# Two-part network: gated FFNs, mixed attention, Hyena branch, modulated MLP layers

A Trainium2 kernel in Tile, and a series of changes to it. Each change is traced through the code, then its result is given.

The kernel runs two layers of `ffn`, `mixer` and `ffn` on `x`, then `second`, which runs `even`, `mlp`, `odd` and a last `mlp` steered by modulation vectors. TensorE accumulates in the PSUM pools `acc` and `tp`; most weights arrive as `wraw` tiles and, except in `ada` and `compress`, are used as `whi` and `wlo` pairs. Small jobs such as the steps of `ada` sit in `self.fill`, are run a few at a time by `tick`, and are finished by `drain_fill`. `ada(i, grp)` sums 16 weight loads into one PSUM tile, adds the bias tile `adab`, and stores 2048 columns of the DRAM tile `self.mods[i]`, which `mod_columns` and `mod_row` read back. Tracked tile accesses and slot releases order the engines.

## The inputs

The reference program's inputs, by name, type and shape:

~~~text
x: float32 [1, 256, 1024]
rel_bias: float32 [32, 12]
ffn1_norm: float32 [2, 1024]
ffn1_w_gate: float32 [2, 1024, 2816]
ffn1_w_up: float32 [2, 1024, 2816]
ffn1_w_down: float32 [2, 2816, 1024]
mix_norm: float32 [2, 1024]
w_in: float32 [2, 1024, 5656]
nsa_q_norm: float32 [2, 64]
nsa_k_norm: float32 [2, 64]
nsa_cmp_pos: float32 [2, 32, 64]
nsa_cmp_k_w1: float32 [2, 2048, 256]
nsa_cmp_k_w2: float32 [2, 256, 64]
nsa_cmp_v_w1: float32 [2, 2048, 256]
nsa_cmp_v_w2: float32 [2, 256, 64]
swa_q_norm: float32 [2, 64]
swa_k_norm: float32 [2, 64]
swa_sinks: float32 [2, 4]
w_up_nsa: float32 [2, 512, 1024]
w_up_sb: float32 [2, 256, 1024]
w_up_swa: float32 [2, 256, 1024]
w_out: float32 [2, 1024, 1024]
ffn2_norm: float32 [2, 1024]
ffn2_w_gate: float32 [2, 1024, 2816]
ffn2_w_up: float32 [2, 1024, 2816]
ffn2_w_down: float32 [2, 2816, 1024]
c_2: float32 [1, 1024]
ctx_2: float32 [1, 256, 1024]
c_ctx_2: float32 [1024]
ada_w_2: float32 [2, 1024, 6144]
ada_b_2: float32 [2, 6144]
norm_mix_g_2: float32 [2, 1024]
norm_mlp_g_2: float32 [2, 1024]
mlp_w1_2: float32 [2, 1024, 4096]
mlp_w2_2: float32 [2, 4096, 1024]
ev_w_in_2: float32 [1, 1024, 2304]
ev_w_out_2: float32 [1, 1024, 1024]
hy_conv_w_2: float32 [1, 3, 1536]
hy_conv_b_2: float32 [1, 1536]
hy_w1_2: float32 [1, 33, 64]
hy_b1_2: float32 [1, 64]
hy_w2_2: float32 [1, 64, 64]
hy_b2_2: float32 [1, 64]
hy_w3_2: float32 [1, 64, 1024]
hy_freq_2: float32 [1, 64]
hy_decay_2: float32 [1, 2, 512]
hy_bias_2: float32 [1, 512]
attn_sink_2: float32 [1, 8]
od_w_in_2: float32 [1, 1024, 8192]
od_w_out_2: float32 [1, 2048, 1024]
ret_log_rate_2: float32 [1, 2, 4]
final_g_2: float32 [1024]
~~~

## The kernel

This version passes the check below. Parts that the changes do not touch are left out, as marked.

~~~python
import math
from contextlib import ExitStack
import numpy as np
import concourse.bacc as bacc
import concourse.bass as bass
import concourse.tile as tile
from concourse import mybir
from concourse.bass_utils import run_bass_kernel_spmd
F32 = mybir.dt.float32
F32R = mybir.dt.float32r
AF = mybir.ActivationFunctionType
ALU = mybir.AluOpType
AX = mybir.AxisListType
PS = bass.MemoryType.PSUM
DRAM = bass.MemoryType.DRAM
D = 1024
S = 256
F1 = 2816
F2 = 4096
NEG = -1e30
EPS = 1e-6
L = 256
HALF = (slice(0, 64), slice(64, 128))
NAT = 5
HY = 14
T1, T2, T3 = 50, 56, 36
FFN_MORE = dict(wraw=3, whi=1, wlo=1)
MIX_MORE = dict(whi=1, wlo=1)
# ... lines 29 to 78 left out
class Net:
    def __init__(self, ctx, nc, tc, a):
        self.nc, self.tc, self.a, self.ctx = nc, tc, a, ctx
        pool = lambda n, b, **k: ctx.enter_context(tc.tile_pool(name=n, bufs=b, **k))
# ... lines 83 to 90 left out
    def load_to(self, pool, src, shape, name, eng=None, **k):
        t = pool.tile(shape, F32, name=name, **k)
        (eng or self.nc.sync).dma_start(t, src)
        return t
    def load_const(self, name):
        src = self.a["c_" + name]
        t = self.const.tile(list(src.shape), F32, name="k_" + name)
        self.nc.gpsimd.dma_start(t, src)
        return t
    def setup(self):
# ... lines 101 to 104 left out
        self.x = self.act.tile([128, 2, D], F32, name="x")
        xs = a["x"].rearrange("b (t p) d -> p (b t) d", p=128)
        nc.sync.dma_start(self.x[:, :, 0:512], xs[:, :, 0:512])
        self.ident = self.const.tile([128, 128], F32, name="k_ident")
        nc.scalar.dma_start(self.ident, a["c_ident"])
        v0 = self.act.tile([16, 128], F32, name="v0")
        nc.scalar.dma_start(v0, a["ffn1_norm"].rearrange("l (k d) -> (l k) d", d=128))
        nc.sync.dma_start(self.x[:, :, 512:1024], xs[:, :, 512:1024])
        ps = self.tp.tile([128, 16], F32, name="tp")
        nc.tensor.transpose(ps, v0, self.ident[:16, :16])
        self.v0 = self.const.tile([128, 16], F32, name="v0T")
        nc.vector.tensor_copy(self.v0, ps)
        self.mhalf = self.const.tile([128, 32], F32, name="mhalf")
        nc.vector.memset(self.mhalf, -0.5)
        self.ones = self.const.tile([128, 128], F32, name="ones")
        nc.vector.memset(self.ones, 1.0)
    def setup_loads(self):
        nc, a = self.nc, self.a
        ld = nc.gpsimd.dma_start
        va = self.act.tile([128, 128], F32, name="junk", bufs=2)
        nc.vector.memset(va, 0.0)
        r = 0
        self.vrow = {}
        for n in ("mix_norm", "ffn2_norm", "norm_mix_g_2", "norm_mlp_g_2"):
            ld(va[r:r + 16], a[n].rearrange("l (k d) -> (l k) d", d=128))
            self.vrow[n] = r
            r += 16
        for n in ("nsa_q_norm", "nsa_k_norm", "swa_q_norm", "swa_k_norm"):
            for j in range(2):
                ld(va[r:r + 2, j * 64:j * 64 + 64], a[n])
            self.vrow[n] = r
            r += 2
        ld(va[r:r + 12], a["hy_conv_b_2"].rearrange("l (k d) -> (l k) d", d=128))
        self.vrow["conv_b"] = r
        r += 12
        ld(va[r:r + 4], a["hy_bias_2"].rearrange("l (k d) -> (l k) d", d=128))
        self.vrow["hy_bias"] = r
        vb = self.act.tile([128, 128], F32, name="junk", bufs=2)
        nc.vector.memset(vb, 0.0)
        ld(vb[0:36], a["hy_conv_w_2"].rearrange("l t (k d) -> (l t k) d", d=128))
        ld(vb[36:68], a["nsa_cmp_pos"].rearrange("l (j p) d -> (l j) (p d)", p=2))
        ld(vb[68:69, 0:64], a["hy_b1_2"])
        ld(vb[69:70, 0:64], a["hy_b2_2"])
        ld(vb[70:71, 0:64], a["hy_freq_2"])
        ld(vb[71:79], a["c_2"].rearrange("l (k d) -> (l k) d", d=128))
        ld(vb[79:87], a["c_ctx_2"].rearrange("(k d) -> k d", d=128))
        self.raw_rows = va, vb
        self.tri = self.load_const("tri")
        self.sbneg = self.load_const("sbneg")
        self.rowvalid = self.load_const("rowvalid")
        self.pick = self.load_const("pick")
    def setup_rest(self):
        nc = self.nc
        va, vb = self.raw_rows
        ps = self.tp.tile([128, 2, 128], F32, name="tp")
        nc.tensor.transpose(ps[:, 0], va, self.ident)
        nc.tensor.transpose(ps[:, 1], vb, self.ident)
        self.va = self.const.tile([128, 128], F32, name="vaT")
        self.vb = self.const.tile([128, 128], F32, name="vbT")
        nc.vector.tensor_copy(self.va, ps[:, 0])
        nc.vector.tensor_copy(self.vb, ps[:, 1])
        self.mixer_consts()
        self.bias_strips()
        self.ada_setup()
    def background(self, steps, tiles=1, wait=0):
        self.fill, self.rate = steps, len(steps) / tiles
        self.credit = -wait * self.rate
    def tick(self):
        self.credit += self.rate
        while self.fill and self.credit >= 1.0:
            self.credit -= 1.0
            self.fill.pop(0)()
    def drain_fill(self):
        while self.fill:
            self.fill.pop(0)()
    def gain(self, name, l):
        if name == "ffn1_norm":
            return self.v0[:, 8 * l:8 * l + 8]
        r = self.vrow[name] + 8 * l
        return self.va[:, r:r + 8]
    def wtile(self, name, shape):
        own = {"wraw": 4, "whi": 3, "wlo": 3}[name]
        more = self.more.get(name, 0)
        i = self.turn[name] = (self.turn.get(name, -1) + 1) % (own + more)
        pool, bufs = (self.wp, own) if i < own else (self.more_pool, more)
        return pool.tile(shape, F32 if name == "wraw" else F32R, name=name, bufs=bufs)
    def more_weights(self, pool=None, **k):
        self.more_pool, self.more, self.turn = pool, k, {}
# ... lines 193 to 206 left out
    def tiles(self, src, nk, c0, cn):
        step = 2 if cn > 256 else 4
        return [(k0, min(step, nk - k0)) for k0 in range(0, nk, step)]
    def gemm(self, lhs, nk, src, c0, cn, nt, k_base=0, mid=None, done=None, skew=(False, False)):
        nc = self.nc
        out = [self.acc.tile([128, 512], F32, name="acc") for _ in range(nt)]
# ... lines 213 to 242 left out
    def gemm_t(self, hT, nk, src, c0, cn, tok, skew=False):
        nc = self.nc
        nt = tok.stop - tok.start
        out = [self.acc.tile([128, 512], F32, name="acc")[:, :nt] for _ in range(cn // 128)]
# ... lines 247 to 275 left out
    def rstd(self, ss, n, inv_n, out=None):
        nc = self.nc
        ms = self.sm.tile([128, 32], F32, name="ms")
        nc.vector.tensor_scalar(ms[:, :n], ss, inv_n, EPS, op0=ALU.mult, op1=ALU.add)
        r = out if out is not None else self.sm.tile([128, 32], F32, name="rs")
        nc.gpsimd.tensor_tensor(r[:, :n], ms[:, :n], self.mhalf[:, :n], op=ALU.pow)
        return r
    def row_stats(self, x, ss, h, nt=2):
        nc = self.nc
        for t in range(nt):
            junk = self.act.tile([128, 512], F32, name="junk", bufs=2)
            nc.scalar.activation(junk, x[:, t, h * 512:h * 512 + 512], AF.Square, accum_out=ss[:, t, h:h + 1])
    def row_rstd(self, ss, nt=2):
        s2 = self.sm.tile([128, 4], F32, name="s2")
        self.nc.vector.tensor_add(s2[:, :nt], ss[:, :nt, 0], ss[:, :nt, 1])
        return self.rstd(s2[:, :nt], nt, 1.0 / D)
    def split_T(self, x, h, w, hi, lo):
        nc = self.nc
        for kp in (2 * h, 2 * h + 1):
            ps = self.tp.tile([128, 2, 256], F32, name="tp")
# ... lines 296 to 309 left out
    def prep(self, x, w):
        h = self.hp.tile([128, 2, 8, 256], F32R, name="hA")
        hi, lo = h[:, 0], h[:, 1]
        ss = self.sm.tile([128, 4, 2], F32, name="ss")
        def half(h):
            self.split_T(x, h, w, hi, lo)
            self.row_stats(x, ss, h)
        def finish():
            lhs = lambda kt, t: (hi[:, kt, t * 128:t * 128 + 128], lo[:, kt, t * 128:t * 128 + 128])
            return lhs, self.row_rstd(ss)
        return half, finish
    def prep_mod(self, x, m, tok, kind, xA):
        nc = self.nc
        ss = self.sm.tile([128, 4, 2], F32, name="ss")
        def half(h):
            for kp in (2 * h, 2 * h + 1):
                ps = self.tp.tile([128, 2, 256], F32, name="tp")
                for j in range(2):
                    kt = 2 * kp + j
                    for t in range(2):
                        nc.tensor.transpose(ps[:, j, t * 128:t * 128 + 128], x[:, t, kt * 128:kt * 128 + 128], self.ident)
                    nc.scalar.activation(xA[:, kt], ps[:, j], AF.Copy, scale=m[:, tok, kind + 1, kt:kt + 1])
            self.row_stats(x, ss, h)
        rb = self.act.tile([128, 1, 256], F32, name="rb", bufs=2)
        def scales():
            r = self.row_rstd(ss)
            dg = self.act.tile([128, 2, 128], F32, name="junk", bufs=2)
            ps = self.tp.tile([128, 2, 128], F32, name="tp")
            for t in range(2):
                nc.vector.tensor_scalar(dg[:, t], self.ident, r[:, t:t + 1], None, op0=ALU.mult)
                nc.tensor.matmul(ps[:, t], self.ones, dg[:, t], start=True, stop=True)
            nc.scalar.copy(rb[:, 0], ps.rearrange("p t k -> p (t k)"))
        def part(hi, lo, cols, kp):
            ks = slice(2 * kp, 2 * kp + 2)
            nc.vector.tensor_mul(xA[:, ks], xA[:, ks], rb.to_broadcast([128, 2, 256]))
            for kt in (2 * kp, 2 * kp + 1):
                sh = m[:, tok, kind, kt:kt + 1]
                nc.scalar.activation(hi[:, kt, cols], xA[:, kt], AF.Identity, bias=sh)
                nc.vector.scalar_tensor_tensor(lo[:, kt, cols], xA[:, kt], sh, hi[:, kt, cols].bitcast(F32),
                                               op0=ALU.add, op1=ALU.subtract)
        def finish(hi, lo, col0, run=True):
            steps = [scales] + [lambda kp=kp: part(hi, lo, slice(col0, col0 + 256), kp) for kp in range(4)]
            if not run:
                return steps
            for f in steps:
                f()
        return half, finish
    def residual(self, x, lhs, nk, src, f, nxt=None):
        nc = self.nc
        for h in range(2):
            def done(t, acc):
                xs = x[:, t, h * 512:h * 512 + 512]
                nc.vector.scalar_tensor_tensor(xs, acc, f, xs, op0=ALU.mult, op1=ALU.add)
            self.gemm(lhs, nk, src, h * 512, 512, 2, done=done, mid=(lambda: nxt[0](0)) if nxt and h == 1 else None)
        if nxt:
            nxt[0](1)
    def ffn(self, x, pre, wg, wu, wd, nxt, hook):
        nc, tc = self.nc, self.tc
        lhs, r = pre[1]()
        with tc.tile_pool(name="ffn", bufs=2) as fp, tc.tile_pool(name="fa", bufs=1) as self.ffp:
            self.more_weights(fp, **FFN_MORE)
            ahi = fp.tile([128, 22, 256], F32R, name="ahi", bufs=1)
            alo = fp.tile([128, 22, 256], F32R, name="alo", bufs=1)
            for c0 in range(0, F1, 512):
                cn = min(512, F1 - c0)
                nb = cn // 128
                g = self.gemm(lhs, 8, wg, c0, cn, 2)
                u = self.gemm(lhs, 8, wu, c0, cn, 2)
                for t in range(2):
                    sg = fp.tile([128, 512], F32, name="sg")
                    nc.scalar.activation(sg[:, :cn], g[t][:, :cn], AF.Silu, scale=r[:, t:t + 1])
                    av = fp.tile([128, 512], F32, name="av")
                    nc.vector.scalar_tensor_tensor(av[:, :cn], u[t][:, :cn], r[:, t:t + 1], sg[:, :cn],
                                                   op0=ALU.mult, op1=ALU.mult)
                    ps = self.tp.tile([128, 4, 128], F32, name="tp")
                    for b in range(nb):
                        nc.tensor.transpose(ps[:, b], av[:, b * 128:b * 128 + 128], self.ident)
                    sl = (slice(None), slice(c0 // 128, c0 // 128 + nb), slice(t * 128, t * 128 + 128))
                    nc.scalar.copy(ahi[sl], ps[:, :nb])
                    nc.vector.tensor_sub(alo[sl], ps[:, :nb], ahi[sl].bitcast(F32))
                if hook:
                    hook(c0 // 512)
            nxt = nxt() if nxt else None
            self.residual(x, lambda kt, t: (ahi[:, kt, t * 128:t * 128 + 128], alo[:, kt, t * 128:t * 128 + 128]),
                          22, wd, 0.5, nxt)
            self.drain_fill()
            self.more_weights()
        return nxt
    def bias_strips(self):
        nc, a = self.nc, self.a
        self.bscratch = self.dram.tile([128, 12 * 384], F32, name="bscratch")
        once = self.dram.tile([12, 384], F32, name="bonce")
        with self.tc.tile_pool(name="bs", bufs=1) as bp:
            oh = bp.tile([32, 384], F32, name="oh")
            nc.sync.dma_start(oh, a["c_onehot"])
            rm = bp.tile([12, 384], F32, name="rm")
            nc.sync.dma_start(rm, a["c_rmask"])
            rb = bp.tile([32, 12], F32, name="rb")
            nc.sync.dma_start(rb, a["rel_bias"])
            ps = self.tp.tile([128, 512], F32, name="tp")
            nc.tensor.matmul(ps[:12, :384], rb, oh, start=True, stop=True)
            row = bp.tile([12, 384], F32, name="brow")
# ... lines 412 to 414 left out
    def strip(self, pool, h0):
        t = pool.tile([128, 4, 256], F32, name="strip", bufs=2)
        b = self.bscratch
        self.nc.sync.dma_start(t, bass.AP(tensor=b.tensor, offset=b.offset + h0 * 384 + 127,
                                          ap=[[12 * 384 - 1, 128], [384, 4], [1, 256]]))
        return t
    def head_stats(self, mp, src, n, r):
        nc = self.nc
        ss = self.sm.tile([128, 2, 8], F32, name="hs")
        for t in range(2):
            sq = self.act.tile([128, 8, 64], F32, name="junk", bufs=2)
            nc.scalar.activation(sq[:, :n], src[:, t].rearrange("p (h d) -> p h d", d=64), AF.Square)
            nc.vector.tensor_reduce(ss[:, t, :n], sq[:, :n], axis=AX.X, op=ALU.add)
        ms = self.sm.tile([128, 2, 8], F32, name="hm")
# ... lines 429 to 431 left out
    def nat(self, mp, w, c0, cn, lhs, r, name):
        nc = self.nc
        acc = self.gemm(lhs, 8, w, c0, cn, 2)
        o = mp.tile([128, 2, 512], F32, name="nat", bufs=NAT)
# ... lines 436 to 438 left out
    def normed_q(self, mp, src, n, gain, name):
        nc = self.nc
        r = self.sm.tile([128, 2, 8], F32, name="hr")
# ... lines 442 to 444 left out
        qT = mp.tile([128, n // 2, 256], F32, name=name, bufs=1)
        for i in range(0, n // 2, 2):
            ps = self.tp.tile([128, 2, 256], F32, name="tp")
# ... lines 448 to 453 left out
    def normed_k(self, mp, src, name):
        nc = self.nc
        r = self.sm.tile([128, 2, 8], F32, name="hr")
        self.head_stats(mp, src, 2, r[:, :, :2])
        kd = mp.tile([128, 2, 2, 2, 64], F32, name="kdup", bufs=1)
# ... lines 459 to 463 left out
    def put_halves(self, dst0, dst1, ps, gain):
        nc = self.nc
        nc.scalar.activation(dst0, ps[0:64], AF.Copy, scale=gain[0:64])
        nc.vector.tensor_scalar(dst1, ps[64:128], gain[64:128], None, op0=ALU.mult)
    def mixer_consts(self):
        nc = self.nc
        self.KC = self.b1.tile([128, 2, 2, 16], F32, name="KC")
        self.PC = self.b1.tile([128, 2, 4, 2, 16], F32, name="PC")
        for t in (self.KC, self.PC):
            nc.gpsimd.memset(t, 0.0)
    def mixer_tiles(self):
        K = self.hp.tile([128, 4096], F32, name="hB")
# ... lines 476 to 479 left out
    def new_hT(self):
        hi = self.hp.tile([128, 8, 512], F32R, name="hA")
        lo = self.hp.tile([128, 8, 512], F32R, name="hB")
        return hi, lo
    def compress(self, mp, kv1, l, out):
        nc, a = self.nc, self.a
        A = self.act.tile([128, 2, 2, 128], F32, name="junk", bufs=2)
        ide = self.ident.rearrange("p (i two) -> p two i", two=2)
        for kv in range(2):
            ps = self.tp.tile([128, 2, 2, 64], F32, name="tp")
# ... lines 490 to 495 left out
        B = mp.tile([128, 16, 2, 2, 16], F32, name="nat", bufs=NAT)
# ... lines 497 to 500 left out
        hp = self.tp.tile([128, 256], F32, name="tp")
        w2 = mp.tile([128, 2, 2, 64], F32, name="cw2", bufs=1)
# ... lines 503 to 513 left out
        def finish():
            hs = mp.tile([128, 256], F32, name="chs", bufs=1)
            nc.scalar.copy(hs, hp)
            pt = self.tp.tile([128, 2, 2, 32], F32, name="tp")
            for h in range(2):
                nc.tensor.matmul(pt[:, h].rearrange("p v n -> p (v n)"), hs[:, h * 128:h * 128 + 128], self.pick, start=True, stop=True)
            th = mp.tile([128, 2, 2, 32], F32, name="cth", bufs=1)
            nc.scalar.activation(th, pt, AF.Tanh, scale=0.5)
            hid = mp.tile([128, 2, 2, 32], F32, name="chid", bufs=1)
            nc.vector.scalar_tensor_tensor(hid, th, 1.0, pt, op0=ALU.add, op1=ALU.mult)
            po = self.tp.tile([32, 2, 64], F32, name="tp")
# ... lines 525 to 527 left out
            c = mp.tile([32, 2, 64], F32, name="cc", bufs=1)
            nc.scalar.activation(c, po, AF.Copy, scale=0.5)
            kc, vc = c[:, 0], c[:, 1]
            sq = mp.tile([32, 64], F32, name="csq", bufs=1)
            ss = self.sm.tile([128, 32], F32, name="css")
            nc.scalar.activation(sq, kc, AF.Square, accum_out=ss[:32, 0:1])
            ms = self.sm.tile([128, 32], F32, name="ms")
            nc.vector.tensor_scalar(ms[:32, :1], ss[:32, :1], 1.0 / 64, EPS, op0=ALU.mult, op1=ALU.add)
            r = self.sm.tile([128, 32], F32, name="rs")
            nc.gpsimd.tensor_tensor(r[:32, :1], ms[:32, :1], self.mhalf[:32, :1], op=ALU.pow)
            kd = mp.tile([32, 2, 64], F32, name="ckd", bufs=1)
            for j in range(2):
                nc.vector.tensor_scalar(kd[:, j], kc, r[:32, 0:1], None, op0=ALU.mult)
            ps = self.tp.tile([128, 2, 16], F32, name="tp")
# ... lines 542 to 546 left out
    def key_tiles(self, kd, dst, gain):
        nc = self.nc
        for g in range(2):
            ps = self.tp.tile([128, 2, 128], F32, name="tp")
# ... lines 551 to 557 left out
    def put_split(self, hi, lo, src):
        self.nc.scalar.copy(hi, src)
        self.nc.vector.tensor_sub(lo, src, hi.bitcast(F32))
    def nsa(self, mp, t, g, qT, strip, sc, vs, vw, vc, gates, yhi, ylo):
# ... lines 562 to 565 left out
        S = mp.tile([128, 4, 2, nk], F32, name="big", bufs=4)
        if t == 0:
            ps = [self.tp.tile([128, 2, 2, 128], F32, name="tp") for _ in HALF]
# ... lines 569 to 575 left out
        else:
            for pr in range(2):
                ps = [self.tp.tile([128, 2, 256], F32, name="tp") for _ in HALF]
# ... lines 579 to 584 left out
        psc = self.tp.tile([128, 2, 32], F32, name="tp")
        for pr in range(2):
            nc.tensor.matmul(psc[:, pr], qT[:, 2 * g + pr, tok], self.KC[:, g].rearrange("p h n -> p (h n)"), start=True, stop=True)
        C = mp.tile([128, 4, 16], F32, name="C", bufs=2)
        nc.vector.scalar_tensor_tensor(C, psc.rearrange("p a (h n) -> p (a h) n", n=16), 0.125, sc[:, t], op0=ALU.mult, op1=ALU.add)
        mx = self.sm.tile([128, 12], F32, name="mx")
        nc.vector.tensor_reduce(mx[:, 0:4], C, axis=AX.X, op=ALU.max)
        nc.vector.tensor_reduce(mx[:, 4:12].rearrange("p (h b) -> p h b", b=2), S, axis=AX.X, op=ALU.max)
        nm = self.sm.tile([128, 12], F32, name="nm")
        nc.vector.tensor_scalar(nm, mx, -1.0, None, op0=ALU.mult)
        sm = self.sm.tile([128, 12], F32, name="sme")
# ... lines 596 to 602 left out
        w = self.sm.tile([128, 12], F32, name="wsm")
# ... lines 604 to 613 left out
        PT = mp.tile([128, 2 * nb, 4, 128], F32, name="big", bufs=4)
        per = 4 // (2 * nb)
        for h0 in range(0, 4, per):
            ps = self.tp.tile([128, per, 2 * nb, 128], F32, name="tp")
# ... lines 618 to 626 left out
        psc = self.tp.tile([32, 4, 128], F32, name="tp")
        for hl in range(4):
            nc.tensor.transpose(psc[:, hl], pc[:, hl].rearrange("p g n -> p (g n)"), self.ident)
        pcT = mp.tile([32, 4, 128], F32, name="pcT", bufs=1)
        nc.scalar.copy(pcT, psc)
        y = self.tp.tile([128, 2, 128], F32, name="tp")
# ... lines 633 to 640 left out
    def stick(self, mp, skT, sv, yhi, ylo):
        nc = self.nc
        Z = mp.tile([128, 4, 384], F32, name="big", bufs=4)
        neg = self.sbneg[:, None, :].to_broadcast([128, 2, 128])
        pa = [self.tp.tile([128, 2, 256], F32, name="tp") for _ in HALF]
        pb = [self.tp.tile([128, 2, 128], F32, name="tp") for _ in HALF]
# ... lines 647 to 657 left out
        E = mp.tile([128, 4, 384], F32, name="big", bufs=4)
# ... lines 659 to 662 left out
        for pr in range(2):
            h = slice(2 * pr, 2 * pr + 2)
            ps = self.tp.tile([128, 2, 256], F32, name="tp")
# ... lines 666 to 668 left out
        ps = self.tp.tile([128, 4, 128], F32, name="tp")
# ... lines 670 to 672 left out
        y = self.tp.tile([128, 2, 256], F32, name="tp")
# ... lines 674 to 680 left out
    def swa(self, mp, t, wqT, strip, wv, sink, yhi, ylo):
# ... lines 682 to 685 left out
        S = mp.tile([128, 4, nk], F32, name="big", bufs=4)
        ps = [self.tp.tile([128, 2, nk], F32, name="tp") for _ in HALF]
# ... lines 688 to 695 left out
        PT = mp.tile([128, nb, 4, 128], F32, name="big", bufs=4)
        per = 4 // nb
        for h0 in range(0, 4, per):
            ps = self.tp.tile([128, per, nb, 128], F32, name="tp")
# ... lines 700 to 703 left out
        y = self.tp.tile([128, 2, 128], F32, name="tp")
# ... lines 705 to 710 left out
    def softmax_sink(self, S, rows, sink):
        nc = self.nc
        mx = self.sm.tile([128, 4], F32, name="smx")
        nc.vector.tensor_reduce(mx, S, axis=AX.X, op=ALU.max)
        nc.vector.tensor_tensor(mx, mx, sink, op=ALU.max)
        nm = self.sm.tile([128, 4], F32, name="snm")
        nc.vector.tensor_scalar(nm, mx, -1.0, None, op0=ALU.mult)
        sm = self.sm.tile([128, 4], F32, name="ssm")
        for h, row in enumerate(rows):
            nc.scalar.activation(row, row, AF.Exp, bias=nm[:, h:h + 1], accum_out=sm[:, h:h + 1])
        es = self.sm.tile([128, 4], F32, name="ses")
# ... lines 722 to 724 left out
        w = self.sm.tile([128, 4], F32, name="sw")
        nc.vector.reciprocal(w, sm)
        return w
    def mixer(self, x, l, pre, nxt):
# ... lines 729 to 732 left out
        with tc.tile_pool(name="mix", bufs=1) as mp:
            self.more_weights(mp, **MIX_MORE)
            M = self.mixer_tiles()
            sink = mp.tile([128, 4], F32, name="sink")
            nc.sync.dma_start(sink, a["swa_sinks"][l:l + 1].to_broadcast([128, 4]))
            yhi = mp.tile([128, 8, 256], F32R, name="yhi")
            ylo = mp.tile([128, 8, 256], F32R, name="ylo")
# ... lines 740 to 745 left out
            skT = mp.tile([128, 2, 256], F32, name="skT")
            for i in range(2):
                ps = self.tp.tile([128, 2, 256], F32, name="tp")
# ... lines 749 to 765 left out
            sc = mp.tile([128, 2, 2, 4, 16], F32, name="sc")
# ... lines 767 to 775 left out
            gates = mp.tile([128, 2, 3, 8], F32, name="gates")
# ... lines 777 to 784 left out
            def gate(b, h):
                acc = self.gemm(lhs, 8, w, 2584 + b * 1024 + h * 512, 512, 2)
                g = mp.tile([128, 2, 512], F32, name="nat", bufs=NAT)
                r2 = mp.tile([128, 2], F32, name="rhalf", bufs=2)
# ... lines 789 to 813 left out
            mhi = mp.tile([128, 8, 256], F32R, name="yhi")
            mlo = mp.tile([128, 8, 256], F32R, name="ylo")
# ... lines 816 to 822 left out
    def ada_setup(self):
        nc = self.nc
        th = self.sm.tile([128, 16], F32, name="cth16", bufs=1)
# ... lines 826 to 828 left out
        self.cT = self.const.tile([128, 8, 32], F32, name="cT")
        nc.vector.memset(self.cT, 0.0)
        for tok in range(2):
            nc.vector.tensor_mul(self.cT[:, :, tok], cv[:, tok * 8:tok * 8 + 8], th[:, tok * 8:tok * 8 + 8])
        self.mods = [self.dram.tile([2, 6 * D], F32, name="mods%d" % i) for i in range(2)]
    def ada(self, i, grp):
        nc, a = self.nc, self.a
        w = a["ada_w_2"][i]
        st = {}
        def step(kt, hf):
            if kt == 0 and hf == 0:
                st["ps"] = self.tp.tile([128, 512], F32, name="tp")
                st["bias"] = bias = self.ffp.tile([128, 512], F32, name="adab")
                nc.gpsimd.memset(bias, 0.0)
                for c in range(4):
                    n0 = (grp * 4 + c) * 512
                    nc.gpsimd.dma_start(bias[32 * c:32 * c + 2], a["ada_b_2"][i:i + 1, n0:n0 + 512].to_broadcast([2, 512]))
            ps = st["ps"]
            raw = self.wtile("wraw", [128, 1024])
            c0 = grp * 2048 + hf * 1024
            nc.sync.dma_start(raw, w[kt * 128:kt * 128 + 128, c0:c0 + 1024])
            for cc in range(2):
                c = 2 * hf + cc
                nc.tensor.matmul(ps[32 * c:32 * c + 32], self.cT[:, kt], raw[:, cc * 512:cc * 512 + 512],
                                 start=kt == 0, stop=kt == 7)
            if kt == 7 and hf == 1:
                m = st["bias"]
                nc.vector.tensor_add(m, ps, m)
                for c in range(4):
                    n0 = (grp * 4 + c) * 512
                    nc.gpsimd.dma_start(self.mods[i][:, n0:n0 + 512], m[32 * c:32 * c + 2])
        return [lambda kt=kt, hf=hf: step(kt, hf) for kt in range(8) for hf in range(2)]
    def mod_columns(self, i):
        nc = self.nc
        raw = self.act.tile([96, 128], F32, name="modraw", bufs=1)
        nc.gpsimd.dma_start(raw, self.mods[i].rearrange("t (k d) -> (t k) d", d=128))
        ps = self.tp.tile([128, 96], F32, name="tp")
        nc.tensor.transpose(ps, raw, self.ident[:96, :96])
        m = self.const.tile([128, 2, 6, 8], F32, name="modT%d" % i)
        nc.vector.tensor_copy(m.rearrange("p t m k -> p (t m k)"), ps)
        for kind, n in ((1, "norm_mix_g_2"), (4, "norm_mlp_g_2")):
            r = self.vrow[n] + 8 * i
            for t in range(2):
                nc.vector.scalar_tensor_tensor(m[:, t, kind], m[:, t, kind], 1.0, self.va[:, r:r + 8],
                                               op0=ALU.add, op1=ALU.mult)
        return m
    def mod_row(self, pool, i, tok, kind, name):
        t = pool.tile([128, D], F32, name=name) if pool else name
        self.nc.gpsimd.dma_start(t, self.mods[i][tok:tok + 1, kind * D:kind * D + D].to_broadcast([128, D]))
        return t
    def add_gated(self, xs, acc, gate):
        nc = self.nc
        tmp = self.act.tile([128, 512], F32, name="junk", bufs=2)
        nc.vector.tensor_mul(tmp, acc, gate)
        nc.vector.tensor_add(xs, xs, tmp)
    def sine(self, pool, arg):
        nc = self.nc
        k = pool.tile([64, 256], F32, name="sink_k", bufs=1)
# ... lines 887 to 896 left out
    def hyena_filter(self):
        nc, tc, a = self.nc, self.tc, self.a
        self.Hd = self.dram.tile([128, 2, 2, 512], F32, name="Hd")
        self.hinv = self.const.tile([128, 4], F32, name="hinv")
        with tc.tile_pool(name="hyf", bufs=1) as hp:
# ... lines 902 to 910 left out
            for i, b in ((0, 68), (1, 69)):
                ps = self.tp.tile([64, 256], F32, name="tp")
                nc.tensor.matmul(ps, w, prev, start=True, stop=True)
                arg = hp.tile([64, 256], F32, name="hyarg%d" % i)
# ... lines 915 to 920 left out
            h = hp.tile([128, 2, 2, 512], F32, name="hyh")
            ex = hp.tile([128, 2, 2, 512], F32, name="hyex")
            for t in range(2):
                nc.scalar.activation(ex[:, t].rearrange("p r d -> p (r d)"), dec, AF.Exp, scale=tn[:, t:t + 1])
                for r in range(2):
                    ps = self.tp.tile([128, 512], F32, name="tp")
# ... lines 927 to 934 left out
            ps = self.tp.tile([128, 4], F32, name="tp")
            for c in range(4):
                nc.tensor.matmul(ps[:, c:c + 1], ex[:, 0, 0, c * 128:c * 128 + 128], self.ones[:, 0:1], start=True, stop=True)
            n2 = self.sm.tile([128, 4], F32, name="hyn2", bufs=1)
# ... lines 939 to 941 left out
            half = self.sm.tile([128, 4], F32, name="hyhalf", bufs=1)
# ... lines 943 to 947 left out
            pr = self.tp.tile([1, 512], F32, name="tp")
# ... lines 949 to 955 left out
            H = hp.tile([128, 2, 2, 512], F32, name="hyh")
            for f in range(2):
                yield
                for r in range(2):
                    ps = self.tp.tile([128, 512], F32, name="tp")
# ... lines 961 to 964 left out
    def even(self, x, ctx, hT, m, new_hT):
# ... lines 966 to 969 left out
        with tc.tile_pool(name="even", bufs=1) as ep:
            big = lambda: ep.tile([128, 4, 512], F32, name="b8", bufs=5)
            yhi = ep.tile([128, 8, 512], F32R, name="yhi")
            ylo = ep.tile([128, 8, 512], F32R, name="ylo")
# ... lines 974 to 976 left out
            kv = ep.tile([128, 4, 256], F32, name="kv")
# ... lines 978 to 984 left out
            def rotate(v, nh, t):
# ... lines 986 to 988 left out
                t1 = self.act.tile([128, 8, 2, 16], F32, name="junk", bufs=2)[:, :nh]
                t2 = self.act.tile([128, 8, 2, 16], F32, name="junk", bufs=2)[:, :nh]
# ... lines 991 to 999 left out
            kd = ep.tile([128, 4, 2, 2, 64], F32, name="b4", bufs=4)
            for t in range(4):
                nc.vector.tensor_copy(kd[:, t], kv[:, t, 0:128].rearrange("p (g one d) -> p g one d", g=2, one=1).to_broadcast([128, 2, 2, 64]))
            KA = ep.tile([128, 2, 512], F32, name="KA")
            for g in range(2):
                ps = self.tp.tile([128, 512], F32, name="tp")
# ... lines 1006 to 1009 left out
            for i in range(4):
                ps = self.tp.tile([128, 512], F32, name="tp")
# ... lines 1012 to 1014 left out
            def attend(t):
# ... lines 1016 to 1018 left out
                o = self.tp.tile([128, 8, 64], F32, name="tp")
                wt = self.sm.tile([128, 8], F32, name="aw")
                for i in range(4):
                    g = i // 2
                    S = ep.tile([128, 2, nk], F32, name="b4", bufs=4)
                    mx = self.sm.tile([128, 2], F32, name="amx")
                    rows = [self.tp.tile([128, nk], F32, name="tp") for _ in HALF]
# ... lines 1026 to 1033 left out
                    nm = self.sm.tile([128, 2], F32, name="anm")
                    nc.vector.scalar_tensor_tensor(nm, mx, 0.125, sk, op0=ALU.mult, op1=ALU.max)
                    nc.vector.tensor_scalar(nm, nm, -1.0, None, op0=ALU.mult)
                    sm = self.sm.tile([128, 2], F32, name="asm")
                    for hp in range(2):
                        nc.scalar.activation(S[:, hp], rows[hp], AF.Exp, bias=nm[:, hp:hp + 1], scale=0.125, accum_out=sm[:, hp:hp + 1])
                    es = self.sm.tile([128, 2], F32, name="aes")
# ... lines 1041 to 1043 left out
                    PT = ep.tile([128, nb, 2, 128], F32, name="b4", bufs=4)
                    per = 4 // nb
                    for h0 in range(0, 2, per):
                        ps = self.tp.tile([128, per, nb, 128], F32, name="tp")
# ... lines 1048 to 1060 left out
                y = self.act.tile([128, 8, 64], F32, name="junk", bufs=2)
                nc.vector.tensor_mul(y, o, wt[:, :, None].to_broadcast([128, 8, 64]))
                y = y.rearrange("p h d -> p (h d)")
                ps = self.tp.tile([128, 4, 128], F32, name="tp")
# ... lines 1065 to 1087 left out
            for t in range(4):
                ps = self.tp.tile([128, 512], F32, name="tp")
# ... lines 1090 to 1095 left out
            both = ep.tile([128, 2, 2, 2, 256], F32, name="b8", bufs=5)
# ... lines 1097 to 1099 left out
            H = self.load_to(ep, self.Hd, [128, 2, 2, 512], "b8", bufs=5)
            for s in range(2):
                Y = []
                for f in range(2):
                    Yf = ep.tile([128, 2, 512], F32, name="b4", bufs=4)
                    Y.append(Yf)
                    zz = []
                    for r in range(2):
                        ps = self.acc.tile([128, 512], F32, name="acc")
                        for t in range(2):
                            nc.tensor.matmul(ps, dft[:, t, r, f * 128:f * 128 + 128], zn[:, 2 * s + t], start=t == 0, stop=t == 1)
                        zz.append(ps)
                    t1 = self.act.tile([128, 512], F32, name="junk", bufs=2)
                    t2 = self.act.tile([128, 512], F32, name="junk", bufs=2)
                    nc.vector.tensor_mul(Yf[:, 0], zz[0], H[:, f, 0])
                    nc.vector.tensor_mul(Yf[:, 1], zz[0], H[:, f, 1])
                    nc.vector.tensor_mul(t1, zz[1], H[:, f, 1])
                    nc.vector.tensor_mul(t2, zz[1], H[:, f, 0])
                    nc.vector.tensor_sub(Yf[:, 0], Yf[:, 0], t1)
                    nc.vector.tensor_add(Yf[:, 1], Yf[:, 1], t2)
                for cp in range(2):
                    ps = self.acc.tile([128, 512], F32, name="acc").rearrange("p (j k) -> p j k", j=2)
                    tmp = self.act.tile([128, 2, 256], F32, name="junk", bufs=2)
# ... lines 1123 to 1133 left out
            gt = ep.tile([128, 2, D], F32, name="b8", bufs=5)
# ... lines 1135 to 1138 left out
    def b8T(self, ep):
        t = ep.tile([128, 8, 256], F32, name="b8", bufs=5)
        return t
    def out_gated(self, x, ctx, lhs, nk, src, rows, pres=None, new_hT=None, after=None):
        nt = 4 if ctx is not None else 2
        hT = None
        for h in range(2):
            last = h == 1 and pres
            if last:
                hT = new_hT()
            def mid():
                for p in pres:
                    p[0](0)
            def done(t, acc):
                if nt == 2:
                    xs, row = x[:, t], rows[0]
                else:
                    xs, row = (ctx[:, t], rows[1]) if t < 2 else (x[:, t - 2], rows[0])
                self.add_gated(xs[:, h * 512:h * 512 + 512], acc, row[:, h * 512:h * 512 + 512])
                if after:
                    after(h, t)
                if last and t % 2:
                    p = pres[t // 2]
                    p[0](1)
                    p[1](*hT, 256 if nt == 2 else 256 * (t // 2))
            self.gemm(lhs, nk, src, h * 512, 512, nt, mid=mid if last else None, done=done, skew=(False, bool(last or after and h)))
        return hT
    def mlp(self, x, ctx, hT, i, make_pres=None, new_hT=None, after=None):
        nc, tc, a = self.nc, self.tc, self.a
        w1, w2 = a["mlp_w1_2"][i], a["mlp_w2_2"][i]
        nt = 4 if ctx is not None else 2
        ntok = 128 * nt
        toks = slice(0, 512) if ctx is not None else slice(256, 512)
        nchunk = 4
        with tc.tile_pool(name="mlp", bufs=1) as mp:
            if ctx is not None:
                self.ffp = mp
                self.background([f for g in range(3) for f in self.ada(1, g)], 46)
            rows = [self.mod_row(mp, i, tok, 5, "gm%d" % tok) for tok in range(2 if ctx is not None else 1)]
            for part in range(F2 // 512 // nchunk):
                parts = []
                for ch in range(nchunk):
                    hi = mp.tile([128, 4, ntok], F32R, name="ahi", bufs=nchunk)
                    lo = mp.tile([128, 4, ntok], F32R, name="alo", bufs=nchunk)
                    accs = self.gemm_t(hT, 8, w1, (part * nchunk + ch) * 512, 512, toks,
                                       skew=ctx is not None and part == 0 and ch == 0)
                    for c, acc in enumerate(accs):
                        rl = mp.tile([128, ntok], F32, name="rl", bufs=2)
                        nc.scalar.activation(rl, acc, AF.Relu)
                        sq = mp.tile([128, ntok], F32, name="sq", bufs=2)
                        nc.vector.tensor_mul(sq, rl, rl)
                        nc.scalar.copy(hi[:, c], sq)
                        nc.vector.tensor_sub(lo[:, c], sq, hi[:, c].bitcast(F32))
                    parts.append((hi, lo))
                lhs = lambda kt, t: tuple(p[:, kt % 4, t * 128:t * 128 + 128] for p in parts[kt // 4])
                r0 = part * nchunk * 512
                last = part == F2 // 512 // nchunk - 1
                pres = make_pres(mp) if last and make_pres else None
                hT2 = self.out_gated(x, ctx, lhs, nchunk * 4, w2[r0:r0 + nchunk * 512], rows, pres, new_hT, after if last else None)
        return hT2
    def odd(self, x, hT, m, new_hT):
        nc, tc, a = self.nc, self.tc, self.a
        w = a["od_w_in_2"][0]
        xh, xl = hT
        lhs = lambda kt, t: (xh[:, kt, t * 128:t * 128 + 128], xl[:, kt, t * 128:t * 128 + 128])
        lat = lambda kt, t: lhs(kt, t + 2)
        with tc.tile_pool(name="odd", bufs=1) as op:
            yhi = op.tile([128, 16, 256], F32R, name="yhi")
            ylo = op.tile([128, 16, 256], F32R, name="ylo")
# ... lines 1208 to 1213 left out
            def vproj(h):
                V = op.tile([128, 4, 512], F32, name="V", bufs=2)
                acc = self.gemm(lhs, 8, w, 2048 + h * 512, 512, 4, skew=(h == 0, False))
                for t in range(4):
                    nc.scalar.copy(V[:, t], acc[t])
                return V
            def turned(accs, pool_name, n, r, tok0, dst):
                cos, sin = tabs[:, 2 * r, tok0:tok0 + n], tabs[:, 2 * r + 1, tok0:tok0 + n]
                t1 = self.act.tile([128, 512], F32, name="junk", bufs=2)[:, :n]
                t2 = self.act.tile([128, 512], F32, name="junk", bufs=2)[:, :n]
# ... lines 1224 to 1229 left out
            for h in range(4):
                V = vproj(h)
                ka = self.gemm_t(hT, 8, w, 1024 + h * 256, 256, slice(0, 512))
                kr = []
                for r in range(2):
                    k = op.tile([128, 2, 512], F32, name="kr", bufs=3)
# ... lines 1236 to 1239 left out
                for r in range(2):
                    q = op.tile([128, 2, 256], F32, name="qr", bufs=3)
# ... lines 1242 to 1244 left out
                for r in range(2):
                    st = op.tile([128, 512], F32, name="strip", bufs=2)
# ... lines 1247 to 1252 left out
                    sT = op.tile([128, 4, 256], F32, name="sT", bufs=2)
                    for pi in range(2):
                        ps = self.tp.tile([128, 2, 256], F32, name="tp")
# ... lines 1256 to 1263 left out
                for r in range(2):
                    g = self.gemm(lat, 8, w, 4096 + r * 2048 + h * 512, 512, 2)
                    sT, plan = sts[r]
                    for t in range(2):
                        sg = op.tile([128, 512], F32, name="sg", bufs=4)
                        nc.scalar.activation(sg, g[t], AF.Tanh, scale=0.5)
                        nc.vector.scalar_tensor_tensor(sg, sg, 1.0, g[t], op0=ALU.add, op1=ALU.mult)
                        o = self.tp.tile([128, 512], F32, name="tp")
# ... lines 1272 to 1275 left out
                        ss = self.sm.tile([128, 32], F32, name="oss")
                        junk = self.act.tile([128, 512], F32, name="junk", bufs=2)
# ... lines 1278 to 1281 left out
                for t in range(2):
                    y = ys[t]
                    nc.vector.tensor_add(y, y, ys[2 + t])
                    ps = self.tp.tile([128, 4, 128], F32, name="tp")
# ... lines 1286 to 1289 left out
            gk = op.tile([128, D], F32, name="kr", bufs=3)
# ... lines 1291 to 1293 left out
            xA = op.tile([128, 8, 256], F32, name="V", bufs=2)
            pre = self.prep_mod(x, m, 0, 3, xA)
            return self.out_gated(x, None, ylhs, 16, a["od_w_out_2"][0], [ga], [pre], new_hT)
    def second(self, x, hT, m0, out):
        nc, tc, a = self.nc, self.tc, self.a
        new_hT = self.new_hT
        with tc.tile_pool(name="h2", bufs=1) as hp:
            ctx = hp.tile([128, 2, D], F32, name="ctx")
            nc.scalar.dma_start(ctx, a["ctx_2"].rearrange("b (t p) d -> p (b t) d", p=128))
            hT = self.even(x, ctx, hT, m0, new_hT)
            m1 = []
            def pres(pool):
                self.drain_fill()
                m1.append(self.mod_columns(1))
                r = []
                for t, tok in ((ctx, 1), (x, 0)):
                    xA = pool.tile([128, 8, 256], F32, name="xA%d" % tok)
                    r.append(self.prep_mod(t, m1[0], tok, 0, xA))
                return r
            hT = self.mlp(x, ctx, hT, 0, pres, new_hT)
            hT = self.odd(x, hT, m1[0], new_hT)
            fg = self.load_to(hp, a["final_g_2"].rearrange("(o d) -> o d", o=1).to_broadcast([128, D]), [128, D], "ctx", eng=nc.gpsimd)
            ss = self.sm.tile([128, 2, 2], F32, name="fss", bufs=1)
            o = out.rearrange("b (t p) d -> p (b t) d", p=128)
            def scale(t, r):
                for j in range(2):
                    c = slice(j * 512, j * 512 + 512)
                    if t:
                        nc.vector.scalar_tensor_tensor(x[:, t, c], x[:, t, c], r[:, 0:1], fg[:, c], op0=ALU.mult, op1=ALU.mult)
                    else:
                        nc.scalar.activation(x[:, t, c], x[:, t, c], AF.Copy, scale=r[:, 0:1])
                        (nc.vector if j else nc.gpsimd).tensor_mul(x[:, t, c], x[:, t, c], fg[:, c])
                    (nc.scalar if j else nc.sync).dma_start(o[:, t, c], x[:, t, c])
            rs = []
            def after(h, t):
                self.row_stats(x[:, t:t + 1], ss[:, t:t + 1], h, 1)
                if h:
                    rs.append(self.row_rstd(ss[:, t:t + 1], 1))
                    if t:
                        scale(0, rs[0])
                        scale(1, rs[1])
            self.mlp(x, None, hT, 1, after=after)
def body(nc, tc, a, out, stage=None):
    with ExitStack() as ctx:
        net = Net(ctx, nc, tc, a)
        x = net.x
        net.hp = ctx.enter_context(tc.tile_pool(name="hp", bufs=1))
        with tc.tile_pool(name="b1", bufs=1) as net.b1:
            pre = net.prep(x, net.gain("ffn1_norm", 0))
            pre[0](0)
            pre[0](1)
            for l in range(2):
                def hook1(chunk):
                    if l == 0 and chunk == 0:
                        net.setup_loads()
                    if l == 0 and chunk == 1:
                        net.setup_rest()
                    if chunk == 1 - l:
                        net.background(net.ada(0, 2 * l), T1)
                pre = net.ffn(x, pre, a["ffn1_w_gate"][l], a["ffn1_w_up"][l], a["ffn1_w_down"][l],
                              lambda: net.prep(x, net.gain("mix_norm", l)), hook1)
                pre = net.mixer(x, l, pre, lambda: net.prep(x, net.gain("ffn2_norm", l)))
                with tc.tile_pool(name="pre", bufs=1) as pp:
                    st = {}
                    def hook2(chunk):
                        if chunk:
                            return
                        if l == 0:
                            g = net.hyena_filter()
                            steps, ada = [lambda: next(g, None)] * HY, net.ada(0, 1)
                            for i, f in enumerate(ada):
                                steps.insert(2 * i, f)
                            net.background(steps, T2)
                            return
                        c = pp.tile([128, 2, D], F32, name="ctx")
                        nc.scalar.dma_start(c, a["ctx_2"].rearrange("b (t p) d -> p (b t) d", p=128))
                        st["m0"] = net.mod_columns(0)
                        st["ctx"] = half, finish = net.prep_mod(c, st["m0"], 1, 0, pp.tile([128, 8, 256], F32, name="xA1"))
                        net.background([lambda: half(0), lambda: half(1)], T3)
                    def nxt():
                        if l == 0:
                            return net.prep(x, net.gain("ffn1_norm", 1))
                        st["hT"] = net.new_hT()
                        net.background(net.fill + st["ctx"][1](*st["hT"], 0, run=False), 8)
                        return net.prep_mod(x, st["m0"], 0, 0, pp.tile([128, 8, 256], F32, name="xA0"))
                    pre = net.ffn(x, pre, a["ffn2_w_gate"][l], a["ffn2_w_up"][l], a["ffn2_w_down"][l], nxt, hook2)
                    if l:
                        pre[1](*st["hT"], 256)
        net.second(x, st["hT"], st["m0"], out)
def kernel(**inputs):
    nc = bacc.Bacc("TRN2", target_bir_lowering=False, num_devices=1)
    arrays, args = {}, {}
    for name, v in list(inputs.items()) + [("c_" + n, v) for n, v in consts().items()]:
        v = np.ascontiguousarray(v)
        arrays["in_%s_dram" % name] = v
        args[name] = nc.dram_tensor("in_%s_dram" % name, v.shape, mybir.dt.from_np(v.dtype), kind="ExternalInput").ap()
    out = nc.dram_tensor("out_0_dram", (1, S, D), F32, kind="ExternalOutput").ap()
# ... lines 1391 to 1395 left out
~~~

## The check

Each version is built for the chip and then run in the instruction-level simulator with its race detector on. The run must end, and the outputs must be finite and agree with the reference within bounds. A version can fail by a data race (a PSUM bank conflict among them), a semaphore race, a deadlock, NaN or inf, wrong values, a read of memory that it has not written, or a refusal by the build. The simulator fills memory that was never written with NaN and refuses most reads of bytes that still belong to an earlier tile. Tile gives a tile its slot at its first write; tiles of one tag take their slots in the order in which the code first writes them, while other ready work may be reordered; a deadlock over slots is found when the kernel is built.

## Change 1, to the kernel above

~~~diff
--- before.py
+++ after.py
@@ -838,7 +838,7 @@
         def step(kt, hf):
             if kt == 0 and hf == 0:
                 st["ps"] = self.tp.tile([128, 512], F32, name="tp")
-                st["bias"] = bias = self.ffp.tile([128, 512], F32, name="adab")
+                st["bias"] = bias = self.ffp.tile([128, 512], F32, name="adab", bufs=1)
                 nc.gpsimd.memset(bias, 0.0)
                 for c in range(4):
                     n0 = (grp * 4 + c) * 512
@@ -1115,8 +1115,8 @@
                     nc.vector.tensor_mul(Yf[:, 1], zz[0], H[:, f, 1])
                     nc.vector.tensor_mul(t1, zz[1], H[:, f, 1])
                     nc.vector.tensor_mul(t2, zz[1], H[:, f, 0])
-                    nc.vector.tensor_sub(Yf[:, 0], Yf[:, 0], t1)
-                    nc.vector.tensor_add(Yf[:, 1], Yf[:, 1], t2)
+                    nc.gpsimd.tensor_sub(Yf[:, 0], Yf[:, 0], t1)
+                    nc.gpsimd.tensor_add(Yf[:, 1], Yf[:, 1], t2)
                 for cp in range(2):
                     ps = self.acc.tile([128, 512], F32, name="acc").rearrange("p (j k) -> p j k", j=2)
                     tmp = self.act.tile([128, 2, 256], F32, name="junk", bufs=2)
~~~

The change gives `adab` an explicit `bufs=1` and moves the subtraction and addition that finish each `Yf` from the Vector engine to GpSimd. Two things are to be checked: whether every operand of the two moved instructions lies in memory that GpSimd can reach, and whether the two `junk` slots of `t1` and `t2` stay held until the GpSimd reads of them are done.

`Yf` is `ep.tile([128, 2, 512], F32, name="b4", bufs=4)`, and `ep` is opened as `tc.tile_pool(name="even", bufs=1)` with no `space`, so it lies in SBUF. `t1` and `t2` come from `self.act`, whose `junk` tile `va` is filled by `ld(va[r:r + 16], ...)`. The Trainium skill's PSUM page bars both DMA and GpSimd from PSUM, so that pool is SBUF too. The PSUM tiles `zz[0]` and `zz[1]` are read only by the four `nc.vector.tensor_mul` lines, which stay. Every operand of the moved lines is within reach of GpSimd.

`junk` has two slots, and `t1` and `t2` fill both. A slot comes free only when every accessor of its tile is done, and the GpSimd instruction is now one of them, so the next `junk` write waits for it. The moved lines depend only on the multiplies printed above them, which need no later `junk` tile, so no circle forms. `adab` already had one slot, since `fa` and `mlp` are opened with `bufs=1`.

Verdict: it passes the check.

Result: the version passed the check.

## Change 2, to the kernel above

~~~diff
--- before.py
+++ after.py
@@ -1342,14 +1342,16 @@
             pre = net.prep(x, net.gain("ffn1_norm", 0))
             pre[0](0)
             pre[0](1)
+            ada0 = []
             for l in range(2):
                 def hook1(chunk):
                     if l == 0 and chunk == 0:
                         net.setup_loads()
                     if l == 0 and chunk == 1:
                         net.setup_rest()
+                        ada0.extend(f for g in range(3) for f in net.ada(0, g))
                     if chunk == 1 - l:
-                        net.background(net.ada(0, 2 * l), T1)
+                        net.background(ada0[24 * l:24 * l + 12], T1)
                 pre = net.ffn(x, pre, a["ffn1_w_gate"][l], a["ffn1_w_up"][l], a["ffn1_w_down"][l],
                               lambda: net.prep(x, net.gain("mix_norm", l)), hook1)
                 pre = net.mixer(x, l, pre, lambda: net.prep(x, net.gain("ffn2_norm", l)))
@@ -1360,7 +1362,7 @@
                             return
                         if l == 0:
                             g = net.hyena_filter()
-                            steps, ada = [lambda: next(g, None)] * HY, net.ada(0, 1)
+                            steps, ada = [lambda: next(g, None)] * HY, ada0[12 + 24 * l:24 + 24 * l]
                             for i, f in enumerate(ada):
                                 steps.insert(2 * i, f)
                             net.background(steps, T2)
@@ -1369,7 +1371,7 @@
                         nc.scalar.dma_start(c, a["ctx_2"].rearrange("b (t p) d -> p (b t) d", p=128))
                         st["m0"] = net.mod_columns(0)
                         st["ctx"] = half, finish = net.prep_mod(c, st["m0"], 1, 0, pp.tile([128, 8, 256], F32, name="xA1"))
-                        net.background([lambda: half(0), lambda: half(1)], T3)
+                        net.background(ada0[12 + 24 * l:24 + 24 * l] + [lambda: half(0), lambda: half(1)], T3)
                     def nxt():
                         if l == 0:
                             return net.prep(x, net.gain("ffn1_norm", 1))
~~~

The change builds all 48 steps of `net.ada(0, g)` into one list, `ada0`, and runs it in four slices of twelve, one per `ffn` call. Two things are to be checked: whether each group's `adab` tile is still in an open pool at the group's last step, and whether all of `self.mods[0]` is written before `mod_columns(0)` reads it.

`ada` returns 8 × 2 = 16 steps per group, so slices of twelve cut through groups. Group 0 runs steps 0 to 11 in the first `ffn` and 12 to 15 in the second. Step 0 takes `adab` from the first call's pool `fa`. Step 15 reads it in `nc.vector.tensor_add(m, ps, m)`, after that pool has closed and the mixer's pool `mix` has been given the returned memory. Until step 15 `adab` keeps its bytes.

`MIX_MORE` puts every fourth `whi` and `wlo` into `mix`. While `mix` waits for `adab`, such a pair cannot be written, so its `wraw` stays unconverted. The accumulation stops there, later weights that wait for `mix` tiles pile up, and with all four `wp` slots held the next `wraw` load has none. Steps 12 to 15 need `wraw` tiles behind the mixer's, so step 15 never frees `adab`, and the circle closes.

At the second place, `ada0[36:48]` holds group 2's store and is queued after `mod_columns(0)`. That unwritten read needs a run, while the deadlock stops the build.

Verdict: it deadlocks.

Result: the version deadlocked.

~~~text
DeadlockException: Deadlock detected!
Tile wraw_1988 (needed by I-1991, InstDMACopy from kernel.py::200) is waiting for a slot of tag 'wraw' (without tag= or offset=, a tile's tag is its name) of pool 'wp' (bufs=4); all of that tag's slots are held by wraw_1796, wraw_1910, wraw_1946, wraw_1952.
If the tiles on a line above must be live at the same time, raise bufs= for their tag or give some of them another tag.
  line 1393, in kernel: with tile.TileContext(nc) as tc:
~~~

## Change 3, to the kernel above

~~~diff
--- before.py
+++ after.py
@@ -23,7 +23,7 @@
 HALF = (slice(0, 64), slice(64, 128))
 NAT = 5
 HY = 14
-T1, T2, T3 = 50, 56, 36
+T1, T2, T3 = 44, 44, 30
 FFN_MORE = dict(wraw=3, whi=1, wlo=1)
 MIX_MORE = dict(whi=1, wlo=1)
 def consts():
@@ -1194,7 +1194,7 @@
                 r0 = part * nchunk * 512
                 last = part == F2 // 512 // nchunk - 1
                 pres = make_pres(mp) if last and make_pres else None
-                hT2 = self.out_gated(x, ctx, lhs, nchunk * 4, w2[r0:r0 + nchunk * 512], rows, pres, new_hT, after if last else None)
+                hT2 = self.out_gated(x, ctx, lhs, nchunk * 4, w2[r0:r0 + nchunk * 512], rows, pres, new_hT)
         return hT2
     def odd(self, x, hT, m, new_hT):
         nc, tc, a = self.nc, self.tc, self.a
@@ -1301,38 +1301,25 @@
             ctx = hp.tile([128, 2, D], F32, name="ctx")
             nc.scalar.dma_start(ctx, a["ctx_2"].rearrange("b (t p) d -> p (b t) d", p=128))
             hT = self.even(x, ctx, hT, m0, new_hT)
-            m1 = []
+            m1 = self.mod_columns(1)
             def pres(pool):
-                self.drain_fill()
-                m1.append(self.mod_columns(1))
                 r = []
                 for t, tok in ((ctx, 1), (x, 0)):
                     xA = pool.tile([128, 8, 256], F32, name="xA%d" % tok)
-                    r.append(self.prep_mod(t, m1[0], tok, 0, xA))
+                    r.append(self.prep_mod(t, m1, tok, 0, xA))
                 return r
             hT = self.mlp(x, ctx, hT, 0, pres, new_hT)
-            hT = self.odd(x, hT, m1[0], new_hT)
+            hT = self.odd(x, hT, m1, new_hT)
             fg = self.load_to(hp, a["final_g_2"].rearrange("(o d) -> o d", o=1).to_broadcast([128, D]), [128, D], "ctx", eng=nc.gpsimd)
-            ss = self.sm.tile([128, 2, 2], F32, name="fss", bufs=1)
+            self.mlp(x, None, hT, 1)
+            ss = self.sm.tile([128, 4, 2], F32, name="ss")
+            for h in range(2):
+                self.row_stats(x, ss, h)
+            r = self.row_rstd(ss)
             o = out.rearrange("b (t p) d -> p (b t) d", p=128)
-            def scale(t, r):
-                for j in range(2):
-                    c = slice(j * 512, j * 512 + 512)
-                    if t:
-                        nc.vector.scalar_tensor_tensor(x[:, t, c], x[:, t, c], r[:, 0:1], fg[:, c], op0=ALU.mult, op1=ALU.mult)
-                    else:
-                        nc.scalar.activation(x[:, t, c], x[:, t, c], AF.Copy, scale=r[:, 0:1])
-                        (nc.vector if j else nc.gpsimd).tensor_mul(x[:, t, c], x[:, t, c], fg[:, c])
-                    (nc.scalar if j else nc.sync).dma_start(o[:, t, c], x[:, t, c])
-            rs = []
-            def after(h, t):
-                self.row_stats(x[:, t:t + 1], ss[:, t:t + 1], h, 1)
-                if h:
-                    rs.append(self.row_rstd(ss[:, t:t + 1], 1))
-                    if t:
-                        scale(0, rs[0])
-                        scale(1, rs[1])
-            self.mlp(x, None, hT, 1, after=after)
+            for t in range(2):
+                nc.vector.scalar_tensor_tensor(x[:, t], x[:, t], r[:, t:t + 1], fg, op0=ALU.mult, op1=ALU.mult)
+                (nc.sync if t else nc.scalar).dma_start(o[:, t], x[:, t])
 def body(nc, tc, a, out, stage=None):
     with ExitStack() as ctx:
         net = Net(ctx, nc, tc, a)
~~~

The change lowers `T1, T2, T3`, calls `mod_columns(1)` right after `even`, drops `drain_fill` from `pres`, and does the final normalisation after the last `mlp` instead of through `after`. Two things are to be checked: whether every step of `ada(1, g)` runs while the `mlp` pool that holds its `adab` is open, and whether `self.mods[1]` is fully written before `mod_columns(1)` reads it.

`mlp` calls `self.background([f for g in range(3) for f in self.ada(1, g)], 46)` inside its `with`, and `self.ffp = mp` makes that pool the home of `adab`. These are 3 × 16 = 48 steps, paced over 46 weight tiles. With two k-blocks per load, the two parts have 2 × (4 × 4 + 2 × 8) = 64 weight tiles, so the steps end inside the pool without the `drain_fill` of `pres`. The lower `T1, T2, T3` only quicken lists that each `ffn` drains anyway. The first place holds.

`self.mods[1]` is stored only under `if kt == 7 and hf == 1:` in a step of `ada(1, grp)`. Those steps are created in `self.mlp(x, ctx, hT, 0, pres, new_hT)`. `m1 = self.mod_columns(1)` now stands before that call, and its first instruction is a DMA from `self.mods[i]` into `raw`. No group has stored a column by then, and the tracked order makes the later stores wait for this read. The DMA therefore reads a wholly unwritten DRAM tile, which the simulator has filled with NaN.

Verdict: it produces NaN or inf.

Result: the version produced NaN or inf.

~~~text
NonfiniteError: mods1_566 has 12288 nan elements, 100%
~~~

## Change 4, on top of change 1

~~~diff
--- before.py
+++ after.py
@@ -366,7 +366,8 @@
     def ffn(self, x, pre, wg, wu, wd, nxt, hook):
         nc, tc = self.nc, self.tc
         lhs, r = pre[1]()
-        with tc.tile_pool(name="ffn", bufs=2) as fp, tc.tile_pool(name="fa", bufs=1) as self.ffp:
+        with tc.tile_pool(name="ffn", bufs=2) as fp:
+            self.ffp = fp
             self.more_weights(fp, **FFN_MORE)
             ahi = fp.tile([128, 22, 256], F32R, name="ahi", bufs=1)
             alo = fp.tile([128, 22, 256], F32R, name="alo", bufs=1)
@@ -1171,9 +1172,6 @@
         toks = slice(0, 512) if ctx is not None else slice(256, 512)
         nchunk = 4
         with tc.tile_pool(name="mlp", bufs=1) as mp:
-            if ctx is not None:
-                self.ffp = mp
-                self.background([f for g in range(3) for f in self.ada(1, g)], 46)
             rows = [self.mod_row(mp, i, tok, 5, "gm%d" % tok) for tok in range(2 if ctx is not None else 1)]
             for part in range(F2 // 512 // nchunk):
                 parts = []
@@ -1301,17 +1299,15 @@
             ctx = hp.tile([128, 2, D], F32, name="ctx")
             nc.scalar.dma_start(ctx, a["ctx_2"].rearrange("b (t p) d -> p (b t) d", p=128))
             hT = self.even(x, ctx, hT, m0, new_hT)
-            m1 = []
+            m1 = self.mod_columns(1)
             def pres(pool):
-                self.drain_fill()
-                m1.append(self.mod_columns(1))
                 r = []
                 for t, tok in ((ctx, 1), (x, 0)):
                     xA = pool.tile([128, 8, 256], F32, name="xA%d" % tok)
-                    r.append(self.prep_mod(t, m1[0], tok, 0, xA))
+                    r.append(self.prep_mod(t, m1, tok, 0, xA))
                 return r
             hT = self.mlp(x, ctx, hT, 0, pres, new_hT)
-            hT = self.odd(x, hT, m1[0], new_hT)
+            hT = self.odd(x, hT, m1, new_hT)
             fg = self.load_to(hp, a["final_g_2"].rearrange("(o d) -> o d", o=1).to_broadcast([128, D]), [128, D], "ctx", eng=nc.gpsimd)
             ss = self.sm.tile([128, 2, 2], F32, name="fss", bufs=1)
             o = out.rearrange("b (t p) d -> p (b t) d", p=128)
@@ -1349,7 +1345,7 @@
                     if l == 0 and chunk == 1:
                         net.setup_rest()
                     if chunk == 1 - l:
-                        net.background(net.ada(0, 2 * l), T1)
+                        net.background(net.ada(l, 0) + net.ada(l, 1), T1)
                 pre = net.ffn(x, pre, a["ffn1_w_gate"][l], a["ffn1_w_up"][l], a["ffn1_w_down"][l],
                               lambda: net.prep(x, net.gain("mix_norm", l)), hook1)
                 pre = net.mixer(x, l, pre, lambda: net.prep(x, net.gain("ffn2_norm", l)))
@@ -1360,7 +1356,7 @@
                             return
                         if l == 0:
                             g = net.hyena_filter()
-                            steps, ada = [lambda: next(g, None)] * HY, net.ada(0, 1)
+                            steps, ada = [lambda: next(g, None)] * HY, net.ada(l, 2)
                             for i, f in enumerate(ada):
                                 steps.insert(2 * i, f)
                             net.background(steps, T2)
@@ -1369,7 +1365,7 @@
                         nc.scalar.dma_start(c, a["ctx_2"].rearrange("b (t p) d -> p (b t) d", p=128))
                         st["m0"] = net.mod_columns(0)
                         st["ctx"] = half, finish = net.prep_mod(c, st["m0"], 1, 0, pp.tile([128, 8, 256], F32, name="xA1"))
-                        net.background([lambda: half(0), lambda: half(1)], T3)
+                        net.background(net.ada(l, 2) + [lambda: half(0), lambda: half(1)], T3)
                     def nxt():
                         if l == 0:
                             return net.prep(x, net.gain("ffn1_norm", 1))
~~~

The change moves the `ada(1, g)` steps from `mlp` into the `ffn` calls, takes `adab` from the `ffn` pool, and calls `mod_columns(1)` right after `even`. Two things are to be checked: whether all three groups of `self.mods[0]` and of `self.mods[1]` are written before `mod_columns` reads them, and whether consecutive groups can share the single `adab` slot without a deadlock.

In `hook1`, layer `l` queues `net.ada(l, 0) + net.ada(l, 1)`, 32 steps; in `hook2` it queues the 16 of `net.ada(l, 2)`. Each `ffn` calls `self.drain_fill()` before its pool closes, and `nxt` carries unfinished steps over in `net.fill + ...`. Group g stores columns 2048·g to 2048·g + 2047, so three groups cover all 6144. `mod_columns(0)` stands in `hook2` with `l` = 1, after both `ffn` calls of `l` = 0 have drained. `mod_columns(1)` stands in `second`, after both calls of `l` = 1. Each read follows all its stores in code order, and the access to the same DRAM tile makes it wait for them.

`adab` has `bufs=1` in `fp`, and only `hook1` puts two groups into one call. Group 1's `nc.gpsimd.memset(bias, 0.0)` waits for group 0's four stores. Those wait for its `tensor_add`, which waits for its 16 × 2 = 32 matmuls. All of these precede the memset and none needs group 1, so the slot comes free. Every group starts and ends within one open pool.

Verdict: it passes the check.

Result: the version passed the check.
